# A change to a kernel

A Trainium2 kernel in raw Bass. Each change is traced through the code before it is run; then its result is given, and at the end why.

## The inputs

From the reference program:

~~~python
D_MODEL = 1024
BATCH = 1
SEQ = 256
DEPTH = 1
CHUNK = 64
PLE_DIM = 256
HEAD_DIM = 64
SWA_HEADS = 8
SWA_KV_HEADS = 2
SWA_GROUP = SWA_HEADS // SWA_KV_HEADS
WINDOW = 128
SWA_BLOCK = WINDOW
FOX_HEADS = 8
FOX_BLOCK = 128
D_FF = 4 * D_MODEL
N_BRANCH = 2
RMS_EPS = 1e-6
SWA_Q = SWA_HEADS * HEAD_DIM
SWA_KV = SWA_KV_HEADS * HEAD_DIM
FOX_W = FOX_HEADS * HEAD_DIM
GATE_W = N_BRANCH * D_MODEL
SPLIT_POINTS = tuple(np.cumsum([SWA_Q, SWA_KV, SWA_KV, FOX_W, FOX_W, FOX_W, FOX_HEADS]).tolist())
D_IN = SPLIT_POINTS[-1] + GATE_W
N_HEADS_A = 8
HEAD_DIM_A = 64
ROT_DIM = HEAD_DIM_A // 4
ROPE_THETA = 500000.0
N_HEADS_IDX = 8
HEAD_DIM_IDX = 64
TOPK_MAX = 256
Q_BLOCK = 128
N_HEADS_R = 4
HEAD_DIM_RK = 128
HEAD_DIM_RV = 256
RET_CHUNK = 128
RET_THETA = 10000.0
D_FF_2 = 2816
NORM_EPS = 1e-6
NEG = -1e30
D_IN_2 = sum(SPLIT_SIZES)
_drawn_inputs = setup_inputs
def setup_inputs(seed=0):
    out = dict(first_inputs(seed))
    for name, value in second_inputs(seed + 1).items():
        if name != "x":
            out[name + "_2"] = value
    return out
def setup_inputs(seed=0):
    import zlib
    import numpy as np
    out = dict(_drawn_inputs(seed))
    spreads = {}
    factors = {'g_mix': 6.805,
     'swa_sinks': 8.0,
     'g_mlp': 3.138,
     'g_ple': 132.809,
     'g_final': 2.716,
     'b_ada_2': 4.975,
     'norm1_w_2': 8.0,
     'gn_w_2': 8.0,
     'norm2_w_2': 8.0,
     'final_norm_w_2': 24.104}
    for name, (base, spread) in spreads.items():
        noise = np.random.default_rng([zlib.crc32(name.encode()), seed]).standard_normal(out[name].shape)
        drawn = base * np.exp(spread * noise) if base else spread * noise
        out[name] = __import__('jax').numpy.asarray(drawn.astype(out[name].dtype))
    for name, factor in factors.items():
        out[name] = (out[name] * factor).astype(out[name].dtype)
    return out
~~~

## The kernel

This version passes the check below. Parts that the changes do not touch are left out, as marked.

~~~python
from contextlib import ExitStack
import numpy as np
import concourse.bass as bass
from concourse import mybir
P = 128
F32 = mybir.dt.float32
F32R = mybir.dt.float32r
BF16 = mybir.dt.bfloat16
ALU = mybir.AluOpType
ACT = mybir.ActivationFunctionType
AX = mybir.AxisListType
SEQ = 256
TILES = SEQ // P
D = 1024
KT = D // P
HD = 64
# ... lines 17 to 21 left out
D_FF = 4096
# ... lines 23 to 30 left out
SPLIT = 4
# ... lines 32 to 40 left out
C_UPPER = C_CAUSAL + KEYS
# ... lines 42 to 47 left out
def constants():
# ... lines 49 to 51 left out
    for t, (k0, k1) in enumerate(TILE_KEYS):
        k = np.arange(k1 - k0)[None, :]
        a = q + t * P
        chunk = a // 64 - k // 64
# ... lines 56 to 75 left out
SIGNALS = {
# ... lines 77 to 84 left out
    "units_used": "PE: units' products done, the split slot is free", "last_first_tile": "PE: first tile of rows of a stage's last unit",
# ... lines 86 to 94 left out
    "natT_copied": "DVE: chunks of transposed q, k copied",
    "f_logit": "DVE: logits", "f_act": "ACT: steps of ln(1 + exp(-|f|))", "log_f": "DVE: log of the gates",
    "cum_done": "PE: cumulative sums", "cum_out": "ACT: their copy", "cum_stored": "their copy in DRAM", "bias_in": "cumulative sums on all partitions", "bias_table": "Pool: heads' tables, cumulative sums and causal mask",
    "scores_done": "PE: minus scores", "rmin_done": "DVE: row minima", "exp_done": "ACT: exponentials", "probs_done": "DVE: probabilities",
    "pt_done": "PE: probabilities transposed", "pt_copied": "ACT: their copy", "pv_done": "PE: heads' outputs",
    "aT_hi": "ACT: pairs of heads, upper halves", "aT_lo": "DVE: pairs of heads, lower halves",
    "index_done": "PE: index heads' products", "index_relu": "ACT: their relu", "index_sum": "DVE: heads added", "selected": "DVE: mask of the selected keys",
    "kq_done": "PE: keys by queries", "decayed": "DVE: times the decay", "av_done": "PE: heads' outputs", "gvar": "DVE: variance + eps",
    "grstd": "Pool: rstd of the group norm", "gshift": "DVE: -mean * rstd", "og_done": "ACT: normed heads", "y_gated": "DVE: gated heads' tiles",
    "gr_done": "DVE: silu gates' tiles", "gn_half": "DVE: group norm's weight / 2",
    "gated": "DVE: branches times their gates", "mixed_done": "DVE: merged halves' tiles",
    "hid_minor": "ACT: copies of the minor products of hidden units", "hid_sums": "DVE: hidden units out of their banks", "relu": "ACT: relu tiles", "squared": "ACT: squared tiles", "first_bank": "PE: first of the two banks of a chunk of hidden units", "hid_hi": "ACT: upper halves",
    "hid_lo": "DVE: lower halves", "pT_done": "PE: p transposed", "pT_hi": "ACT: upper half", "pT_lo": "DVE: lower half",
    "pp0_done": "ACT: bank 0 of p's projection copied", "pg_exp": "ACT: tanh of the embedding's gate",
    "c_tanh": "ACT: tanh(c / 2)", "silu_now": "DVE: this tile's silu(c)", "ada_used": "DVE: pieces of w_ada summed",
# ... lines 110 to 116 stand in the diff
    def __init__(self):
        self.slot, self.landed, self.loads = [], [], []
        self.count = [0] * RAW
    def add(self, loads, slot=None):
        u = len(self.slot)
        s = u % RAW if slot is None else slot
        self.count[s] += 16 * len(loads)
        self.slot.append(s)
        self.landed.append(self.count[s])
        self.loads.append(loads)
        return u
    def previous(self, u):
# ... lines 129 to 132 left out
def build(nc, x, p, g_mix, w_in, b_forget, swa_sinks, w_br_swa, w_br_fox, w_mix_out, g_mlp, w_ff1, w_ff2,
# ... lines 134 to 144 left out
    for parts in CH1:
        for kp in range(4):
# ... lines 147 to 149 left out
        for half in range(2):
# ... lines 151 to 153 left out
    for half, kp in SQUARE:
        st.add([(0, 512, pair(w_mix_out[0], kp, 512 * half, 512))])
    U_FF = len(st.slot)
    for kp in range(4):
        st.add([(0, 512, pair(ff1, kp, 0, 512))])
    U_FFL = len(st.slot)
    FF_CHUNKS = D_FF // 512
    for j in range(1, FF_CHUNKS):
        for kp in range(4):
            st.add([(0, 512, pair(ff1, kp, 512 * j, 512))])
        for kk in range(4):
            st.add([(0, 512, wide(ff2, 4 * (j - 1) + kk))])
    U_FFE = len(st.slot)
    for kk in range(4):
        st.add([(0, 512, wide(ff2, 4 * (FF_CHUNKS - 1) + kk))])
    U_PP = len(st.slot)
    for kk in range(2):
        st.add([(0, 512, wide(w_ple_proj[0], kk))])
    U_PG = len(st.slot)
    for half in range(2):
        for kp in range(4):
# ... lines 175 to 178 left out
        for kp in range(4):
            st.add([(0, n, pair(w_in_2, kp, c, n))])
    U_BR2 = len(st.slot)
    for half in range(2):
        for kp in range(2):
            st.add([(0, 512, pair(w_attn_proj_2, kp, 512 * half, 512))])
    U_RP = len(st.slot)
    for half in range(2):
        for kp in range(4):
            st.add([(0, 512, pair(w_ret_proj_2, kp, 512 * half, 512))])
    U_WO = len(st.slot)
    for half, kp in SQUARE:
        st.add([(0, 512, pair(w_out_2, kp, 512 * half, 512))])
    U_FN = len(st.slot)
# ... lines 193 to 205 left out
    U_FNL = U_FN + 4
# ... lines 207 to 211 left out
    with ExitStack() as ctx:
# ... lines 213 to 215 left out
        def sem(name):
            return sems[name]
        raw = sb("raw", [P, RAW, 2, 512])
        w_hi = sb("w_hi", [P, SPLIT, 2, 512], F32R)
        w_lo = sb("w_lo", [P, SPLIT, 2, 512], F32R)
        xT = sb("xT", [P, KT, 2, SEQ], F32R)
        xT_hi, xT_lo = xT[:, :, 0, :], xT[:, :, 1, :]
        sT = sb("sT", [P, KT, 2, SEQ], F32R)
        sT_hi, sT_lo = sT[:, :, 0, :], sT[:, :, 1, :]
# ... lines 225 to 231 left out
        halves = sb("halves", [P, 32])
# ... lines 233 to 245 left out
        upper = cst[:, C_UPPER:C_UPPER + P]
# ... lines 247 to 327 left out
        ffn_hid = z(1024, 2, 2 * 256)
        ffn_act = z(2048, 2, 2 * 256)
        def values(pad):
            return pad[:, :, HD:].rearrange("p t (h d) -> p t h d", d=2 * HD)[:, :, :, 0:HD]
        B = ctx.enter_context(nc.psum_tensor("B", [P, 8, 512], F32))
        landed = [ctx.enter_context(nc.semaphore(f"landed{i}")) for i in range(RAW)]
        hi_done, lo_done, units_used = sem("hi_done"), sem("lo_done"), sem("units_used")
# ... lines 335 to 338 left out
        def _(sp):
            def load(u):
                prev = st.previous(u)
                if prev is not None:
                    sp.wait_ge(lo_done, prev + 1)
# ... lines 344 to 349 left out
            for kk, name in enumerate((sem("first_in"), landed[0])):
# ... lines 351 to 365 left out
            with sp.Fori(1, FF_CHUNKS) as j:
                for r in range(8):
                    sp.wait_ge(lo_done, j * 8 + (U_FFL + r - RAW - 7))
# ... lines 369 to 375 left out
            with sp.Fori(0, (FN_CHUNKS - 1) // 2) as i:
                for q in range(12):
                    u = U_FNL + q
                    j0, e = 1 + q // 6, q % 6
                    sp.wait_ge(lo_done, i * 12 + (u - FFN_RAW + 1))
# ... lines 381 to 390 left out
            for t, c0, n, ready, count in ((0, 0, 512, "y_scaled", 1), (0, 512, 512, "y_scaled", 2), (1, 0, SEQ, "y_scaled", 3),
                                           (1, 512, SEQ, "y_ready", TILES + 1), (1, SEQ, SEQ, "y_scaled", 4), (1, 512 + SEQ, SEQ, "y_ready", TILES + 2)):
                sp.wait_ge(sem(ready), count)
# ... lines 394 to 396 left out
        def _(pool):
# ... lines 398 to 433 left out
            for i, v in enumerate((2, 5)):
                part = ada_acc[0:1, v * D:(v + 1) * D]
                nc.gpsimd.tensor_tensor(part, part, gate_b[0:1, i, :], ALU.add).then_inc(sem("gate_bias_added"), 1)
# ... lines 437 to 467 left out
        def _(act):
# ... lines 469 to 471 left out
                    act.wait_ge(sem("out_gated"), u - U_WO + 1)
# ... lines 473 to 516 left out
            def head_pt(n):
# ... lines 518 to 520 left out
                nc.scalar.activation(probT[:, n % 2, :], B[:, 6, 0:KEYS], ACT.Copy).then_inc(sem("pt_copied"), 1)
            def head_out_hi(m, kt):
                act.wait_ge(sem("pv_done"), 2 * m + 2)
                nc.scalar.activation(sT_hi[:, kt, :], B[:, 7, (m % 2) * SEQ:(m % 2 + 1) * SEQ], ACT.Copy).then_inc(sem("aT_hi"), 1)
# ... lines 525 to 529 left out
            nc.scalar.activation(vec[:, 0:8], B[:, 7, 0:8], ACT.Copy).then_inc(sem("vec_done"), 1)
            act.wait_ge(sem("vec_done"), 1)
            for kk, (bank, x_half) in enumerate(((2, sem("x_hi")), (6, sem("wt_hi")))):
                act.wait_ge((sem("x_T"), sem("wt_done"))[kk], 1)
                nc.scalar.activation(xT_hi[:, kk, :], B[:, bank, 0:SEQ], ACT.Copy,
                                     scale=vec[:, V_GMIX + kk:V_GMIX + kk + 1]).then_inc(x_half, 1)
                if kk == 0:
                    act.wait_ge(sem("first_in"), 16)
                    nc.scalar.activation(w_hi[:, 0, 0, :], raw[:, 0, 0, :], ACT.Copy).then_inc(sem("first_hi"), 1)
            wt[0] = 1
            act.wait_ge(landed[0], 16)
            nc.scalar.activation(w_hi[:, 0, 1, :], raw[:, 0, 1, :], ACT.Copy).then_inc(hi_done, 1)
# ... lines 542 to 544 left out
            for kk, upper_half in enumerate((sem("second_hi"), hi_done)):
                nc.scalar.activation(w_hi[:, 1, kk, :], raw[:, st.slot[1], kk, :], ACT.Copy).then_inc(upper_half, 1)
# ... lines 547 to 556 left out
            for c in range(5):
                split_to(4 * c + 3 + AHEAD)
                if c == 1:
# ... lines 560 to 564 left out
                    nc.scalar.activation(vec[:, 8:], B[:, 7, 8:V_ROWS], ACT.Copy).then_inc(sem("vec_done"), 1)
# ... lines 566 to 591 left out
            for n in range(2 * HEADS + 4):
# ... lines 593 to 602 left out
                if n == 0:
# ... lines 604 to 606 left out
                    nc.scalar.activation(fa, fa, ACT.Exp, scale=-1.0).then_inc(sem("f_act"), 1)
                    act.wait_ge(sem("f_act"), 2)
                    nc.scalar.activation(fa, fa, ACT.Ln, bias=1.0).then_inc(sem("f_act"), 1)
                if n == 1:
                    act.wait_ge(sem("cum_done"), 1)
                    nc.scalar.activation(cum[:, :], B[0:HEADS, 7, 0:KEYS], ACT.Copy).then_inc(sem("cum_out"), 1)
# ... lines 613 to 625 left out
            nc.scalar.activation(ctmp, vec[:, V_C:V_C + 8], ACT.Tanh, scale=0.5).then_inc(sem("c_tanh"), 1)
# ... lines 627 to 631 left out
            def hidden_minor(j_done, chunks):
                for b in range(2):
                    if b == 0:
                        act.wait_ge(sem("first_bank"), chunks)
# ... lines 636 to 639 left out
            def relu2(count):
                for b in range(2):
                    act.wait_ge(sem("hid_sums"), count - 1 + b)
                    nc.scalar.activation(nat[:, 0, b, :], nat[:, 0, b, :], ACT.Relu).then_inc(sem("relu"), 1)
            def square(count):
                for b in range(2):
                    act.wait_ge(sem("relu"), count - 1 + b)
                    nc.scalar.activation(nat[:, 1, b, :], nat[:, 0, b, :], ACT.Square).then_inc(sem("squared"), 1)
            def hidden_hi(b, count):
                act.wait_ge(sem("squared"), count)
                nc.scalar.activation(xT_hi[:, 2 * b:2 * b + 2, :], nat[:, 1, b, :].rearrange("p (k n) -> p k n", k=2),
                                     ACT.Copy).then_inc(sem("hid_hi"), 1)
            split_to(U_FF + 3 + AHEAD)
            for b in range(2):
                if b == 0:
                    act.wait_ge(sem("first_bank"), 1)
# ... lines 656 to 661 left out
            with act.Fori(1, FF_CHUNKS) as j:
                def loop_split(r):
# ... lines 664 to 666 left out
                    nc.scalar.activation(w_hi[:, u % SPLIT, :, :], raw[:, st.slot[u], :, :], ACT.Copy).then_inc(hi_done, 1)
# ... lines 668 to 682 left out
            nc.scalar.activation(xT_hi[:, 4:6, :], B[:, 0, :].rearrange("p (k n) -> p k n", k=2), ACT.Copy).then_inc(sem("pT_hi"), 1)
# ... lines 684 to 688 left out
            nc.scalar.activation(pp0, B[:, 0, :], ACT.Copy).then_inc(sem("pp0_done"), 1)
            def ple_gate(half, t):
                nc.scalar.activation(pg[:, t, 512 * half:512 * half + 512], B[:, 4 + 2 * half + t, :], ACT.Tanh,
                                     scale=half_rstd[:, 1, t:t + 1]).then_inc(sem("pg_exp"), 1)
            def ple_squares(half, t, which=(0, 1)):
                if 0 in which:
                    squares(3, half, sem("h_done"), 9 + 2 * half, tiles=(t,))
                if 1 in which:
                    squares(4, half, sem("hg_done"), 1 + 2 * half, pg, tiles=(t,))
# ... lines 698 to 702 left out
            nc.scalar.activation(ada_rows, B[:, 0, :], ACT.Copy).then_inc(sem("ada_rows_out"), 1)
# ... lines 704 to 720 left out
            def modulate(bank, kt0, a, b, buf, pairs=(0, 1)):
                if 0 in pairs:
# ... lines 723 to 725 left out
                    if modulated[0] > 3:
                        act.wait_ge(sem("affine_lo"), 2 * (modulated[0] - 3))
                v = buf[:, (modulated[0] - 1) % 3, :]
                for pair in pairs:
                    for kk in (2 * pair, 2 * pair + 1):
                        k = kt0 + kk
                        m = nc.scalar.activation(v[:, kk * P:(kk + 1) * P], B[:, bank, kk * P:(kk + 1) * P], ACT.Identity,
                                                 scale=a[:, k:k + 1], bias=b[:, k:k + 1])
# ... lines 734 to 742 left out
            for q in range(60):
# ... lines 744 to 746 left out
                if q == 1:
                    act.wait_ge(sem("gate_sum"), 1)
                    nc.scalar.activation(gate_rows, B[:, 4, :], ACT.Copy).then_inc(sem("gate_rows_out"), 1)
                    act.wait_ge(sem("ada_rows_2"), 1)
                    act.wait_ge(sem("ada_rows_in"), 16)
                    nc.scalar.activation(ada_rows, B[:, 5, :], ACT.Copy).then_inc(sem("ada_rows_out"), 1)
# ... lines 753 to 791 left out
                if q >= 47 and (q - 47) % 3 == 0 and (q - 47) // 3 < R_HEADS:
# ... lines 793 to 796 left out
                    for t in range(TILES):
                        last = nc.scalar.activation(nat[:, i % 2, t, 0:R_DV], B[:, 6 + i % 2, t * R_DV:(t + 1) * R_DV], ACT.Identity,
                                                    scale=grstd[:, i, t:t + 1], bias=gshift[:, i, t:t + 1])
# ... lines 800 to 807 left out
            for half in range(2):
                squares(5, half, sem("h_done"), 13 + half, tiles=(0,))
            split_to(U_FN + 1)
            squares(5, 0, sem("h_done"), 14, tiles=(1,))
# ... lines 812 to 815 left out
            squares(5, 1, sem("h_done"), 15, tiles=(1,))
            split_to(U_FN + 3)
            modulate(5, 0, gate_a2, ada_col[:, 16:24], temp2)
            modulate(7, 4, gate_a2, ada_col[:, 16:24], temp2)
            def ffn_hi(par, count):
                act.wait_ge(sem("ffn_hid"), count)
                nc.scalar.activation(sT_hi[:, 2 * par:2 * par + 2, :], ffn_hid[:, par, :].rearrange("p (k n) -> p k n", k=2),
                                     ACT.Copy).then_inc(sem("ffn_hi"), 1)
            def ffn_minor(par, count, used):
                act.wait_ge(sem("first_bank"), count)
                for i, v in enumerate((ffn_gate, ffn_hid)):
                    if i:
                        act.wait_ge(units_used, used)
                    nc.scalar.activation(v[:, par, :].rearrange("p (k n) -> p k n", k=2), B[:, 2 * i:2 * i + 2, SEQ:2 * SEQ], ACT.Copy)\
                        .then_inc(sem("ffn_minor"), 1)
            def ffn_tanh(par, sums):
# ... lines 832 to 840 stand in the diff
                    per = 64 if len(st.loads[u]) == 2 else 32
                    if q in (4, 5, 10, 11) or last and q in (12, 13):
                        act.wait_ge(sem("down_gated"), i * 4 + {4: 1, 5: 2, 10: 3, 11: 4, 12: 5, 13: 6}[q])
                    else:
                        act.wait_ge(landed[st.slot[u]], i * per + st.landed[u])
                    act.wait_ge(units_used, i * 12 + (u - SPLIT + 1))
                    nc.scalar.activation(w_hi[:, u % SPLIT, :, :], raw[:, st.slot[u], :, :], ACT.Copy).then_inc(hi_done, 1)
# ... lines 848 to 858 stand in the diff
            def scale_out(i, t, c0, n, at):
                nc.scalar.activation(h[:, t, c0:c0 + n], temp[:, i, at:at + n], ACT.Copy, scale=rstd[:, 6, t:t + 1]).then_inc(sem("y_scaled"), 1)
            for t, half in ((0, 0), (0, 1), (1, 0)):
                squares(6, half, sem("h_done"), 18 + t + half, tiles=(t,))
            act.wait_ge(sem("out_weighted"), 2)
            act.wait_ge(sem("rstd_done"), 8)
            scale_out(0, 0, 0, 512, 0)
            act.wait_ge(sem("h_done"), 21)
            act.wait_ge(sem("squares"), squared_so_far[0])
            nc.scalar.activation(junk[:, 0:SEQ], h[:, 1, 512:512 + SEQ], ACT.Square, scale=D ** -0.5,
                                 accum_out=sq[:, 6, 1, 1:2]).then_inc(sem("squares"), 1)
            scale_out(1, 0, 512, 512, 0)
# ... lines 871 to 875 left out
        def _(dve):
# ... lines 877 to 882 left out
            def split_to(u_last):
                for u in range(done[0], u_last + 1):
                    dve.wait_ge(hi_done, u + 1)
                    n = spans(u)
                    nc.vector.tensor_tensor(w_lo[:, u % SPLIT, :, 0:n], raw[:, st.slot[u], :, 0:n],
                                            w_hi[:, u % SPLIT, :, 0:n].bitcast(F32), ALU.subtract).then_inc(lo_done, 1)
# ... lines 889 to 904 left out
            def mean_square_of(k, t, count):
                dve.wait_ge(sem("squares"), count)
                nc.vector.scalar_tensor_tensor(ms[:, k, t:t + 1], sq[:, k, 0, t:t + 1], EPS, sq[:, k, 1, t:t + 1], ALU.add,
                                               ALU.add).then_inc(sem("ms_done"), 1)
            def mean_square(k, count):
                dve.wait_ge(sem("squares"), count)
# ... lines 911 to 950 left out
            def head_out_lo(m, kt):
                dve.wait_ge(sem("aT_hi"), m + 1)
                nc.vector.tensor_tensor(sT_lo[:, kt, :], B[:, 7, (m % 2) * SEQ:(m % 2 + 1) * SEQ],
                                        sT_hi[:, kt, :].bitcast(F32), ALU.subtract).then_inc(sem("aT_lo"), 1)
# ... lines 955 to 965 left out
            for kk, (x_upper, x_lower, upper_half, lower_half) in enumerate(((sem("x_hi"), sem("x_lo"), sem("first_hi"), sem("first_lo")),
                                                                             (sem("wt_hi"), sem("wt_lo"), hi_done, lo_done))):
                dve.wait_ge(x_upper, 1)
                nc.vector.scalar_tensor_tensor(xT_lo[:, kk, :], B[:, (2, 6)[kk], 0:SEQ], vec[:, V_GMIX + kk:V_GMIX + kk + 1],
                                               xT_hi[:, kk, :].bitcast(F32), ALU.mult, ALU.subtract).then_inc(x_lower, 1)
                dve.wait_ge(upper_half, 1)
                nc.vector.tensor_tensor(w_lo[:, 0, kk, :], raw[:, 0, kk, :], w_hi[:, 0, kk, :].bitcast(F32),
                                        ALU.subtract).then_inc(lower_half, 1)
# ... lines 974 to 976 left out
            for kk, (upper_half, lower_half) in enumerate(((sem("second_hi"), sem("second_lo")), (hi_done, lo_done))):
                dve.wait_ge(upper_half, 1 + kk)
                nc.vector.tensor_tensor(w_lo[:, 1, kk, :], raw[:, st.slot[1], kk, :], w_hi[:, 1, kk, :].bitcast(F32),
                                        ALU.subtract).then_inc(lower_half, 1)
# ... lines 981 to 993 left out
            def qk_columns(chunk, banks, dst, root, units=None):
                for b, bank in enumerate(banks):
                    v = nat[:, 0, b, :].rearrange("p (k n) -> p k n", k=2)
                    if b == 0:
                        dve.wait_ge(sem("evac_part"), chunk + 1)
                    else:
                        dve.wait_ge(sem("evac"), chunk + 3)
                    nc.vector.tensor_tensor(v, B[:, bank:bank + 2, 0:SEQ], v, ALU.add).then_inc(sem("qk_sums"), 1)
                    dve.wait_ge(sem("qk_sums"), 2 * chunk + b + 1)
# ... lines 1003 to 1027 left out
            for n in range(2 * HEADS + 4):
                if n == 0:
                    dve.wait_ge(sem("f_act"), 3)
                    nc.vector.scalar_tensor_tensor(lf, fz, 0.0, fa, ALU.min, ALU.subtract).then_inc(sem("log_f"), 1)
# ... lines 1032 to 1047 left out
            def merge(half, count):
                for t in range(TILES):
                    dve.wait_ge(sem("gated"), count + t + 1)
# ... lines 1051 to 1099 left out
            def hidden_lo(i, count):
                    dve.wait_ge(sem("hid_hi"), count)
                    nc.vector.tensor_tensor(xT_lo[:, 2 * i:2 * i + 2, :], nat[:, 1, i, :].rearrange("p (k n) -> p k n", k=2),
                                            xT_hi[:, 2 * i:2 * i + 2, :].bitcast(F32), ALU.subtract).then_inc(sem("hid_lo"), 1)
            def hidden_sums(count):
                for b in range(2):
                    v = nat[:, 0, b, :].rearrange("p (k n) -> p k n", k=2)
                    dve.wait_ge(sem("hid_minor"), count + b)
# ... lines 1108 to 1110 left out
            with dve.Fori(1, FF_CHUNKS) as j:
# ... lines 1112 to 1114 left out
                for r in range(AHEAD, 8 + AHEAD):
                    u = U_FFL + r
                    dve.wait_ge(hi_done, j * 8 + (u - 7))
                    nc.vector.tensor_tensor(w_lo[:, u % SPLIT, :, :], raw[:, st.slot[u], :, :],
                                            w_hi[:, u % SPLIT, :, :].bitcast(F32), ALU.subtract).then_inc(lo_done, 1)
# ... lines 1120 to 1132 left out
            nc.vector.tensor_tensor(xT_lo[:, 4:6, :], B[:, 0, :].rearrange("p (k n) -> p k n", k=2), xT_hi[:, 4:6, :].bitcast(F32),
                                    ALU.subtract).then_inc(sem("pT_lo"), 1)
# ... lines 1135 to 1182 left out
            def split_modulated(t, kt0, buf, pairs=(0, 1)):
# ... lines 1184 to 1186 left out
                rows = slice(t * P, (t + 1) * P)
                v = buf[:, i % 3, :].rearrange("p (k n) -> p k n", k=4)
                for pair in pairs:
# ... lines 1190 to 1192 left out
                    nc.vector.tensor_tensor(xT_lo[:, k:k + 2, rows], v[:, 2 * pair:2 * pair + 2, :], xT_hi[:, k:k + 2, rows].bitcast(F32),
                                            ALU.subtract).then_inc(sem("affine_lo"), 1)
# ... lines 1195 to 1222 left out
            def rotate(x1, x2, cos, sin, shape):
# ... lines 1224 to 1231 left out
                nc.vector.tensor_tensor(x2, v[2], x2, ALU.add).then_inc(sem("roped"), 1)
# ... lines 1233 to 1335 left out
            def merge2(half, count):
                for t in range(TILES):
                    dve.wait_ge(sem("gated"), count + t + 1)
                    nc.vector.tensor_tensor(nat[:, half, t, :], gates2[0, half][:, t, :], gates2[1, half][:, t, :], ALU.add)\
                        .then_inc(sem("mixed_done"), 1)
            def gate_out(units):
                for i in units:
# ... lines 1343 to 1345 left out
                    nc.vector.tensor_tensor(v, v, gate_b[:, 0:1, 512 * half:512 * half + 512].to_broadcast([P, 2, 512]), ALU.mult)\
                        .then_inc(sem("out_gated"), 1)
# ... lines 1348 to 1392 left out
            split_modulated(1, 0, temp2, (0,))
            split_modulated(1, 0, temp2, (1,))
            split_to(U_FN + 2)
            split_modulated(1, 4, temp2, (0,))
            split_to(U_FN + 3)
            split_modulated(1, 4, temp2, (1,))
            def ffn_lo(par, count):
                dve.wait_ge(sem("ffn_hi"), count)
                nc.vector.tensor_tensor(sT_lo[:, 2 * par:2 * par + 2, :], ffn_hid[:, par, :].rearrange("p (k n) -> p k n", k=2),
                                        sT_hi[:, 2 * par:2 * par + 2, :].bitcast(F32), ALU.subtract).then_inc(sem("ffn_lo"), 1)
            def ffn_hidden(par, count, minor):
                for i, v in enumerate((ffn_gate, ffn_hid)):
# ... lines 1405 to 1418 stand in the diff
                    dve.wait_ge(hi_done, i * 12 + (u + 1))
                    nc.vector.tensor_tensor(w_lo[:, u % SPLIT, :, :], raw[:, st.slot[u], :, :],
                                            w_hi[:, u % SPLIT, :, :].bitcast(F32), ALU.subtract).then_inc(lo_done, 1)
                def gate_down(q):
                    u = U_FNL + q
                    dve.wait_ge(landed[st.slot[u]], i * (64 if len(st.loads[u]) == 2 else 32) + st.landed[u])
                    v = raw[:, st.slot[u], :, :]
                    nc.vector.tensor_tensor(v, v, gate_b[:, 1, :].rearrange("p (h n) -> p h n", h=2), ALU.mult).then_inc(sem("down_gated"), 1)
                for half in range(2):
                    for q in range(FFN_AHEAD, 4 + FFN_AHEAD):
                        ffn_split(6 * half + q)
                        if q < 4:
# ... lines 1431 to 1437 stand in the diff
                        ffn_split(6 * half + 5 + FFN_AHEAD)
                    else:
                        ffn_split(6 * half + 5 + FFN_AHEAD)
                        ffn_lo(1 - half, i * 2 + (half + 2))
            with dve.Fori(0, FN_LAST) as i:
                ffn_two_chunks(i, False)
            ffn_two_chunks(FN_LAST, True)
            def add_out(t, half, bank, c0=0, n=512):
                v = h[:, t, 512 * half + c0:512 * half + c0 + n]
                nc.vector.tensor_tensor(v, B[:, bank, 0:n], v, ALU.add).then_inc(sem("h_done"), 1)
            def weight_out(i, t, half):
                dve.wait_ge(sem("h_done"), 18 + i)
# ... lines 1450 to 1454 left out
            for half in range(2):
                dve.wait_ge(sem("ffn_out"), half + 1)
# ... lines 1457 to 1459 left out
            dve.wait_ge(sem("ffn_out"), 3)
            add_out(1, 0, 5)
            weight_out(2, 1, 0)
            for piece in range(2):
                dve.wait_ge(sem("ffn_out"), 4 + piece)
# ... lines 1465 to 1471 left out
            for piece in range(2):
                cols = slice(512 + SEQ * piece, 512 + SEQ * (piece + 1))
# ... lines 1474 to 1476 left out
        def _(pe):
# ... lines 1478 to 1481 left out
            def unit_pair(u, xh, xl, kt0, banks, first, last, n=None):
                n = spans(u) if n is None else n
                s = u % SPLIT
                for kk in range(2):
                    for t in range(TILES):
                        rows = slice(t * P, (t + 1) * P)
# ... lines 1488 to 1490 left out
            def rows_of(t):
                return slice(t * P, (t + 1) * P)
            def unit_pair_lows_last(u, xh, xl, kt0, banks, last):
# ... lines 1494 to 1498 left out
                for lows in ("weights", "rows") if last else ("rows", "weights"):
                    if lows == "rows":
                        pe.wait_ge(sem("wt_lo"), u + 1)
                    else:
                        pe.wait_ge(lo_done, u + 1)
                    for kk in range(2):
                        for t in range(TILES):
                            if lows == "rows":
                                m = nc.tensor.matmul(B[:, banks[t], :], xl[:, kt0 + kk, rows_of(t)], w_hi[:, s, kk, :], start=False,
                                                     stop=last and kk == 1)
                            else:
                                m = nc.tensor.matmul(B[:, banks[t], :], xh[:, kt0 + kk, rows_of(t)], w_lo[:, s, kk, :], start=False, stop=False)
                m.then_inc(units_used, 1)
            def unit_T(u, xh, xl, kt0, banks, first, last):
                s = u % SPLIT
                for i in range(4):
                    bank, c0 = banks[i // 2], SEQ * (i % 2)
                    cols = slice(i * P, (i + 1) * P)
                    for kk in range(2):
                        o, xk, xlk = B[:, bank, c0:c0 + SEQ], xh[:, kt0 + kk, :], xl[:, kt0 + kk, :]
                        nc.tensor.matmul(o, w_hi[:, s, kk, cols], xk, start=first and kk == 0 and i % 2 == 0, stop=False)
                        nc.tensor.matmul(o, w_hi[:, s, kk, cols], xlk, start=False, stop=False)
                        m = nc.tensor.matmul(o, w_lo[:, s, kk, cols], xk, start=False, stop=last and kk == 1 and i % 2 == 1)
# ... lines 1522 to 1531 stand in the diff
                        nc.tensor.matmul(B[:, i, :], w_hi[:, s, kk, cols], x2[:, kt0 + kk, :, :].rearrange("p e n -> p (e n)"),
                                         start=first and kk == 0, stop=False)
                    for kk in range(2):
                        m = nc.tensor.matmul(B[:, i, SEQ:2 * SEQ], w_lo[:, s, kk, cols], x2[:, kt0 + kk, 0, :], start=False,
                                             stop=last and kk == 1)
                    if last and i == 1:
                        m.then_inc(sem("first_bank"), 1)
                m.then_inc(units_used, 1)
            def unit_T2_banks(u, x2, kt0, banks, first, last):
                s = u % SPLIT
                for i in range(4):
                    cols = slice(i * P, (i + 1) * P)
                    for kk in range(2):
                        nc.tensor.matmul(B[:, banks[i], :], w_hi[:, s, kk, cols], x2[:, kt0 + kk, :, :].rearrange("p e n -> p (e n)"),
                                         start=first and kk == 0, stop=False)
                    for kk in range(2):
                        m = nc.tensor.matmul(B[:, banks[i], SEQ:2 * SEQ], w_lo[:, s, kk, cols], x2[:, kt0 + kk, 0, :], start=False,
                                             stop=last and kk == 1)
                m.then_inc(units_used, 1)
            def unit_rows(u, xh, xl, kt0, t, bank, first, last):
                s, n = u % SPLIT, spans(u)
                rows = slice(t * P, (t + 1) * P)
                for kk in range(2):
# ... lines 1555 to 1580 stand in the diff
                    rows = slice(t * P, (t + 1) * P)
                    for kk in range(2):
                        m = mm3(B[:, banks[t], :], xh[:, kt0 + kk, rows], xl[:, kt0 + kk, rows], w_hi[:, s, kk, :], w_lo[:, s, kk, :],
                                False, kk == 1)
                    m.then_inc(units_used if t else sem("last_first_tile"), 1)
            def unit_wide(u, xh, xl, kt, banks, first, last, closed=None):
                s = u % SPLIT
                for t in range(TILES):
                    rows = slice(t * P, (t + 1) * P)
                    for half in range(2):
                        m = mm3(B[:, banks[t][half], :], xh[:, kt, rows], xl[:, kt, rows], w_hi[:, s, half, :], w_lo[:, s, half, :],
                                first, last or banks[t][half] == closed)
                m.then_inc(units_used, 1)
            def transposes(banks, src, name, nk=2):
                for i, b in enumerate(banks):
                    for kk in range(nk):
                        for t in range(TILES):
                            m = nc.tensor.transpose(B[:, b, kk * SEQ + t * P:kk * SEQ + (t + 1) * P], src(t, 2 * i + kk), ident)
                    m.then_inc(sem(name), 1)
# ... lines 1600 to 1618 left out
            def pair_scores(n, qT, keys, opens, name):
                for t, (k0, k1) in enumerate(TILE_KEYS):
                    for odd in range(2):
                        rows = slice(odd * HD, (odd + 1) * HD)
# ... lines 1623 to 1637 left out
            for c in range(5):
                banks = (2 * (c % 2), 2 * (c % 2) + 1)
                for kp in range(4):
# ... lines 1641 to 1652 left out
                    if u == 1:
                        for kk, (upper_half, lower_half) in enumerate(((sem("second_hi"), sem("second_lo")), (hi_done, lo_done))):
# ... lines 1655 to 1667 left out
                    elif c in (2, 3):
                        pe.wait_ge(lo_done, u + 1)
                        unit_T2_banks(u, xT, 2 * kp, ((0, 1, 6, 7), (2, 3, 4, 5))[c - 2], kp == 0, kp == 3)
                    elif u:
                        pe.wait_ge(lo_done, u + 1)
                        unit_pair(u, xT_hi, xT_lo, 2 * kp, banks, kp == 0, kp == 3)
                    else:
                        for kk, (x_upper, upper_half, x_lower, lower_half) in enumerate((
                                (sem("x_hi"), sem("first_hi"), sem("x_lo"), sem("first_lo")), (sem("wt_hi"), hi_done, sem("wt_lo"), lo_done))):
# ... lines 1677 to 1708 left out
            for n in range(2 * HEADS + 4):
# ... lines 1710 to 1712 left out
                if n < 16:
# ... lines 1714 to 1717 left out
                    pe.wait_ge(lo_done, u + 1)
                    unit_pair(u, xT_hi, xT_lo, 2 * kp, (2 * (c % 2), 2 * (c % 2) + 1), kp == 0, kp == 3)
                else:
# ... lines 1721 to 1726 left out
                    pe.wait_ge(lo_done, u + 1)
# ... lines 1728 to 1746 left out
                if n == 1:
# ... lines 1748 to 1753 left out
                    nc.tensor.matmul(B[0:HEADS, 7, SEQ:KEYS], lf[:, 1, :], upper, start=False, stop=True).then_inc(sem("cum_done"), 1)
# ... lines 1755 to 1757 left out
            for i in range(4):
                u = U_BR + 4 + i
                pe.wait_ge(lo_done, u + 1)
# ... lines 1761 to 1766 left out
            for i, (half, kp) in enumerate(SQUARE):
# ... lines 1768 to 1771 left out
                pe.wait_ge(lo_done, U_MO + i + 1)
# ... lines 1773 to 1782 left out
            for kp in range(4):
                u = U_FF + kp
                pe.wait_ge(sem("wt_lo"), 8 + kp + 1)
                pe.wait_ge(lo_done, u + 1)
# ... lines 1787 to 1791 left out
            def hidden_chunk(j, opens):
                for r in range(4):
                    pe.wait_ge(lo_done, j * 8 + (U_FFL + r - 7))
                    unit_T2(U_FFL + r, sT, 2 * r, r == 0, r == 3, "relu", j * 2 - 1 if r == 0 else None)
                for r in range(4):
                    if r % 2 == 0:
                        pe.wait_ge(sem("hid_lo"), j * 2 - (1 if r == 0 else 0))
                    pe.wait_ge(lo_done, j * 8 + (U_FFL + r - 3))
# ... lines 1800 to 1805 left out
            for r in range(4):
                if r % 2 == 0:
                    pe.wait_ge(sem("hid_lo"), 2 * FF_CHUNKS - 1 + r // 2)
                pe.wait_ge(lo_done, U_FFE + r + 1)
                unit_wide(U_FFE + r, xT_hi, xT_lo, r, acc, False, r == 3)
            pe.wait_ge(sem("pT_lo"), 1)
            for r in range(2):
                pe.wait_ge(lo_done, U_PP + r + 1)
# ... lines 1814 to 1822 left out
            for kp in range(4):
                pe.wait_ge(sem("wt_lo"), 12 + (kp + 1 if kp else 2))
                pe.wait_ge(lo_done, U_PG + kp + 1)
# ... lines 1826 to 1830 left out
            for kp in range(4):
                pe.wait_ge(lo_done, U_PG + 4 + kp + 1)
                m = unit_rows(U_PG + 4 + kp, sT_hi, sT_lo, 2 * kp, 0, 6, kp == 0, kp == 3)
            m.then_inc(sem("last_first_tile"), 1)
            for kp in range(4):
                unit_rows(U_PG + 4 + kp, sT_hi, sT_lo, 2 * kp, 1, 7, kp == 0, kp == 3).then_inc(units_used, 1)
# ... lines 1837 to 1852 left out
            for kp in range(4):
# ... lines 1854 to 1857 left out
                pe.wait_ge(sem("affine_lo"), kp + 1)
                pe.wait_ge(lo_done, U_IN2 + kp + 1)
                unit_rows(U_IN2 + kp, xT_hi, xT_lo, 2 * kp, 0, 0, kp == 0, kp == 3)
            for kp in range(4):
                pe.wait_ge(sem("affine_lo"), 4 + kp + 1)
                unit_rows(U_IN2 + kp, xT_hi, xT_lo, 2 * kp, 1, 1, kp == 0, kp == 3).then_inc(units_used, 1)
            NAT_T = {10: (4, (6, 7), 2), 11: (5, (4,), 1), 15: (6, (6, 7), 2), 19: (7, (6, 7), 2), 27: (8, (6, 7), 2), 31: (9, (6, 7), 2)}
            for q in range(4, 60):
# ... lines 1866 to 1871 left out
                pe.wait_ge(lo_done, u + 1)
# ... lines 1873 to 1934 left out
            for i in range(4):
# ... lines 1936 to 1938 left out
                pe.wait_ge(lo_done, u + 1)
                unit_pair(u, sT_hi, sT_lo, 2 * (i % 2), ((2, 3), (0, 1))[i // 2], i % 2 == 0, i % 2 == 1)
            for i in range(8):
# ... lines 1942 to 1944 left out
                pe.wait_ge(lo_done, u + 1)
# ... lines 1946 to 1949 left out
            for i, (half, kp) in enumerate(SQUARE[0:4]):
                if half == 0:
                    pe.wait_ge(sem("wt_lo"), 20 + kp + 1)
                pe.wait_ge(lo_done, U_WO + i + 1)
# ... lines 1954 to 1957 left out
            for t in range(TILES):
                for i, (half, kp) in enumerate(SQUARE[4:8], 4):
# ... lines 1960 to 1964 left out
                    if t == 0:
                        if half == 0:
                            pe.wait_ge(sem("wt_lo"), 20 + kp + 1)
                        pe.wait_ge(lo_done, u + 1)
                    m = unit_rows(u, sT_hi, sT_lo, 2 * kp, t, 4 + 2 * half + t, False, kp == 3)
                    if t:
                        m.then_inc(units_used, 1)
                    elif kp == 3:
                        m.then_inc(sem("last_first_tile"), 1)
            for kp in range(4):
                if kp == 3:
                    pe.wait_ge(sem("h_done"), 16)
                    pe.wait_ge(sem("rstd_id"), 4)
# ... lines 1978 to 1993 stand in the diff
                        u = U_FNL + 6 * half + e
# ... lines 1995 to 2003 stand in the diff
            with pe.Fori(1, FN_LAST) as i:
                two_chunks(i, False)
            two_chunks(FN_LAST, False, True)
            pe.wait_ge(sem("ffn_lo"), FN_CHUNKS)
            pe.wait_ge(lo_done, U_FNE + 1)
            for t in range(TILES):
                rows = slice(t * P, (t + 1) * P)
                for half in range(2):
                    own = t == 1 and half == 1
                    for piece in range(2 if own else 1):
                        n = SEQ if own else 2 * SEQ
                        cols = slice(SEQ * piece, SEQ * piece + n)
                        for e in range(2):
                            k = (U_FNE + e) % SPLIT
                            o = B[:, piece if own else acc[t][half], 0:n]
                            if t == 0 and half == 0 and e == 1:
# ... lines 2020 to 2022 left out
                                pe.wait_ge(lo_done, U_FNE + 2)
# ... lines 2024 to 2027 left out
                        m.then_inc(sem("ffn_out"), 1)
# ... lines 2029 to 2047 left out
~~~

## The check

Each version is built for the chip and then run in the instruction-level simulator with its race detector on. The run must end, and the outputs must be finite and agree with the reference within bounds. A version can fail by a data race, a semaphore race, a deadlock, NaN or inf, wrong values, a read of memory that it has not written, or a refusal by the build. The simulator fills memory that was never written with NaN and refuses most reads of bytes that still belong to an earlier tile.

## Change 1, to the kernel above

~~~diff
--- before.py
+++ after.py
@@ -110,7 +110,7 @@
     "gate_bias_added": "Pool: gates' bias", "gate_b_in": "gates on all partitions", "gate_sum": "PE: half the gates, summed over the partitions", "gate_rows_out": "ACT: their copy",
     "ada_rows": "PE: the first norm's shift and scale summed over the partitions", "ada_rows_2": "PE: the second norm's", "ada_rows_out": "ACT: their copy", "ada_cols": "PE: as columns",
     "mod_1": "DVE: columns of the first norm", "mod_2": "DVE: columns of the second norm",
-    "ffn_minor": "ACT: copies of the minor products of a chunk's gate and up part", "ffn_sums": "DVE: a chunk's gate (odd counts) and up part (even) out of their banks", "ffn_tanh": "ACT: tanh(gate / 2)", "ffn_silu": "DVE: twice silu", "ffn_hid": "DVE: twice the hidden units",     "ffn_hi": "ACT: upper halves", "ffn_lo": "DVE: lower halves", "ffn_out": "PE: the output's banks", "out_gated": "DVE: units of w_out times the gate's columns", "down_gated": "DVE: units of w_ffn_down times the gate's columns", "y_scaled": "ACT: parts of the output scaled",
+    "first_rows": "PE: tiles of rows of the second feed-forward's first chunk", "first_evac": "DVE: their hidden units, the bank is free", "first_T": "PE: that chunk transposed", "ffn_minor": "ACT: copies of the minor products of a chunk's gate and up part", "ffn_sums": "DVE: a chunk's gate (odd counts) and up part (even) out of their banks", "ffn_tanh": "ACT: tanh(gate / 2)", "ffn_silu": "DVE: twice silu", "ffn_hid": "DVE: twice the hidden units",     "ffn_hi": "ACT: upper halves", "ffn_lo": "DVE: lower halves", "ffn_out": "PE: the output's banks", "out_gated": "DVE: units of w_out times the gate's columns", "down_gated": "DVE: units of w_ffn_down times the gate's columns", "y_scaled": "ACT: parts of the output scaled",
     "out_weighted": "DVE: a part of the residual times final_norm_w_2",
 }
 class Stream:
@@ -832,9 +832,11 @@
                 act.wait_ge(sem("ffn_sums"), sums)
                 nc.scalar.activation(ffn_act[:, par, :], ffn_gate[:, par, :], ACT.Tanh, scale=0.5).then_inc(sem("ffn_tanh"), 1)
             split_to(U_FN + 3 + FFN_AHEAD)
-            ffn_minor(0, FF_CHUNKS + 1, U_FN + 4)
-            ffn_tanh(0, 1)
-            ffn_hi(0, 1)
+            for t in range(TILES):
+                act.wait_ge(sem("first_rows"), t + 1)
+                nc.scalar.activation(ffn_act[:, 0, SEQ * t:SEQ * (t + 1)], B[:, t, 0:SEQ], ACT.Tanh, scale=0.5).then_inc(sem("ffn_tanh"), 1)
+            act.wait_ge(sem("first_T"), 1)
+            nc.scalar.activation(sT_hi[:, 0:2, :], B[:, 4, :].rearrange("p (k n) -> p k n", k=2), ACT.Copy).then_inc(sem("ffn_hi"), 1)
             def ffn_two_chunks(i, last):
                 def ffn_split(q):
                     u = U_FNL + q
@@ -848,11 +850,11 @@
                 for half in range(2):
                     for q in range(FFN_AHEAD, 4 + FFN_AHEAD):
                         ffn_split(6 * half + q)
-                    ffn_minor(1 - half, i * 2 + (FF_CHUNKS + half + 2), i * 12 + (U_FNL + 6 * half + 4))
-                    ffn_tanh(1 - half, i * 4 + (2 * half + 3))
+                    ffn_minor(1 - half, i * 2 + (FF_CHUNKS + half + 1), i * 12 + (U_FNL + 6 * half + 4))
+                    ffn_tanh(1 - half, i * 4 + (2 * half + 1))
                     for q in range(4 + FFN_AHEAD, 6 + FFN_AHEAD):
                         ffn_split(6 * half + q)
-                    ffn_hi(1 - half, i * 2 + (half + 2))
+                    ffn_hi(1 - half, i * 2 + (half + 1))
             with act.Fori(0, FN_LAST) as i:
                 ffn_two_chunks(i, False)
             ffn_two_chunks(FN_LAST, True)
@@ -1405,14 +1407,21 @@
                     v = v[:, par, :].rearrange("p (k n) -> p k n", k=2)
                     dve.wait_ge(sem("ffn_minor"), minor + i)
                     nc.vector.tensor_tensor(v, B[:, 2 * i:2 * i + 2, 0:SEQ], v, ALU.add).then_inc(sem("ffn_sums"), 1)
-                dve.wait_ge(sem("ffn_tanh"), count)
+                dve.wait_ge(sem("ffn_tanh"), count + 1)
                 a = ffn_act[:, par, :]
                 nc.vector.scalar_tensor_tensor(a, a, 1.0, ffn_gate[:, par, :], ALU.add, ALU.mult).then_inc(sem("ffn_silu"), 1)
-                dve.wait_ge(sem("ffn_silu"), count)
+                dve.wait_ge(sem("ffn_silu"), count + 1)
                 nc.vector.tensor_tensor(ffn_hid[:, par, :], ffn_hid[:, par, :], a, ALU.mult).then_inc(sem("ffn_hid"), 1)
             split_to(U_FN + 3 + FFN_AHEAD)
-            ffn_hidden(0, 1, 1)
-            ffn_lo(0, 1)
+            for t in range(TILES):
+                a = ffn_act[:, 0, SEQ * t:SEQ * (t + 1)]
+                dve.wait_ge(sem("ffn_tanh"), t + 1)
+                nc.vector.scalar_tensor_tensor(a, a, 1.0, B[:, t, 0:SEQ], ALU.add, ALU.mult).then_inc(sem("ffn_silu"), 1)
+                dve.wait_ge(sem("ffn_silu"), t + 1)
+                nc.vector.tensor_tensor(ffn_hid[:, 0, SEQ * t:SEQ * (t + 1)], B[:, t, SEQ:2 * SEQ], a, ALU.mult).then_inc(sem("first_evac"), 1)
+            dve.wait_ge(sem("ffn_hi"), 1)
+            nc.vector.tensor_tensor(sT_lo[:, 0:2, :], B[:, 4, :].rearrange("p (k n) -> p k n", k=2), sT_hi[:, 0:2, :].bitcast(F32),
+                                    ALU.subtract).then_inc(sem("ffn_lo"), 1)
             def ffn_two_chunks(i, last):
                 def ffn_split(q):
                     u = U_FNL + q
@@ -1431,7 +1440,7 @@
                             gate_down(6 * half + q + 2)
                         elif last and half:
                             gate_down(6 * half + q + 2)
-                    ffn_hidden(1 - half, i * 2 + (half + 2), i * 4 + (2 * half + 3))
+                    ffn_hidden(1 - half, i * 2 + (half + 2), i * 4 + (2 * half + 1))
                     ffn_split(6 * half + 4 + FFN_AHEAD)
                     if last and half:
                         ffn_lo(1 - half, i * 2 + (half + 2))
@@ -1522,10 +1531,13 @@
                     if last and i == 1:
                         m.then_inc(sem("first_bank"), 1)
                 m.then_inc(units_used, 1)
-            def unit_T2(u, x2, kt0, first, last, sums=None, free=None):
+            def unit_T2(u, x2, kt0, first, last, sums=None, free=None, order=range(4)):
                 s = u % SPLIT
-                for i in range(4):
-                    if free is not None and i % 2 == 0:
+                for i in order:
+                    if sums == "first_evac":
+                        if i < 2:
+                            pe.wait_ge(sem(sums), i + 1)
+                    elif free is not None and i % 2 == 0:
                         pe.wait_ge(sem(sums), free + i // 2)
                     cols = slice(i * P, (i + 1) * P)
                     for kk in range(2):
@@ -1555,26 +1567,16 @@
                     m = mm3(B[:, bank, 0:n], xh[:, kt0 + kk, rows], xl[:, kt0 + kk, rows], w_hi[:, s, kk, 0:n], w_lo[:, s, kk, 0:n],
                             first and kk == 0, last and kk == 1)
                 return m
-            def unit_T2_first(u, x2, kt0, first):
+            def rows_by_upper(u, kt0, t, first):
                 s = u % SPLIT
-                for i in range(4):
-                    cols = slice(i * P, (i + 1) * P)
-                    for kk in range(2):
-                        nc.tensor.matmul(B[:, i, :].rearrange("p (e n) -> p e n", e=2)[:, :, 0:P], w_hi[:, s, kk, cols],
-                                         x2[:, kt0 + kk, :, 0:P], start=first and kk == 0, stop=False)
-            def unit_T2_second(u, x2, kt0, last, tiles=range(4)):
+                for kk in range(2):
+                    for i, rows in enumerate((xT_hi, xT_lo)):
+                        nc.tensor.matmul(B[:, t, :], rows[:, kt0 + kk, rows_of(t)], w_hi[:, s, kk, :], start=first and kk == 0 and i == 0, stop=False)
+            def rows_by_lower(u, kt0, t, last):
                 s = u % SPLIT
-                for i in tiles:
-                    cols = slice(i * P, (i + 1) * P)
-                    for kk in range(2):
-                        nc.tensor.matmul(B[:, i, :].rearrange("p (e n) -> p e n", e=2)[:, :, P:2 * P], w_hi[:, s, kk, cols],
-                                         x2[:, kt0 + kk, :, P:2 * P], start=False, stop=False)
-                        m = nc.tensor.matmul(B[:, i, SEQ:2 * SEQ], w_lo[:, s, kk, cols], x2[:, kt0 + kk, 0, :], start=False,
-                                             stop=last and kk == 1)
-                    if last and i == 1:
-                        m.then_inc(sem("first_bank"), 1)
-                if 3 in tiles:
-                    m.then_inc(units_used, 1)
+                for kk in range(2):
+                    m = nc.tensor.matmul(B[:, t, :], xT_hi[:, kt0 + kk, rows_of(t)], w_lo[:, s, kk, :], start=False, stop=last and kk == 1)
+                return m
             def last_unit(u, xh, xl, kt0, banks):
                 s = u % SPLIT
                 for t in range(TILES):
@@ -1978,16 +1980,23 @@
                     normed_rows(h, 1, (5, 7))
                 pe.wait_ge(sem("affine_lo"), 8 + kp + 1)
                 pe.wait_ge(hi_done, U_FN + kp + 1)
-                unit_T2_first(U_FN + kp, xT, 2 * kp, kp == 0)
+                rows_by_upper(U_FN + kp, 2 * kp, 0, kp == 0)
             for kp in range(2):
                 pe.wait_ge(sem("affine_lo"), 12 + kp + 1)
+                rows_by_upper(U_FN + kp, 2 * kp, 1, kp == 0)
                 pe.wait_ge(lo_done, U_FN + kp + 1)
-                unit_T2_second(U_FN + kp, xT, 2 * kp, False)
-            for tiles in ((0, 1), (2, 3)):
-                for kp in (2, 3):
-                    pe.wait_ge(sem("affine_lo"), 12 + kp + 1)
-                    pe.wait_ge(lo_done, U_FN + kp + 1)
-                    unit_T2_second(U_FN + kp, xT, 2 * kp, kp == 3, tiles)
+                for t in range(TILES):
+                    m = rows_by_lower(U_FN + kp, 2 * kp, t, False)
+                m.then_inc(units_used, 1)
+            for kp in (2, 3):
+                pe.wait_ge(lo_done, U_FN + kp + 1)
+                m = rows_by_lower(U_FN + kp, 2 * kp, 0, kp == 3)
+            m.then_inc(sem("first_rows"), 1)
+            for kp in (2, 3):
+                pe.wait_ge(sem("affine_lo"), 12 + kp + 1)
+                rows_by_upper(U_FN + kp, 2 * kp, 1, False)
+                m = rows_by_lower(U_FN + kp, 2 * kp, 1, kp == 3)
+                m.then_inc(units_used, 1)
             def two_chunks(i, opens, last=False):
                 for half in range(2):
                     for e in range(6):
@@ -1995,9 +2004,14 @@
                         if e == 4:
                             pe.wait_ge(sem("ffn_lo"), i * 2 + (half + 1))
                         pe.wait_ge(lo_done, i * 12 + (u + 1))
-                        if e < 4:
-                            unit_T2(u, xT, 2 * e, e == 0, e == 3, "ffn_sums", i * 4 + (2 * half + 1) if e == 0 else None)
-                        else:
+                        if opens and half == 0 and e == 0:
+                            unit_T2(u, xT, 0, True, False, "first_evac", None, (2, 3, 0, 1))
+                        elif e < 4:
+                            unit_T2(u, xT, 2 * e, e == 0, e == 3, "ffn_sums", i * 4 + (2 * half - 1) if e == 0 else None)
+                        if opens and half == 0 and e == 1:
+                            pe.wait_ge(sem("first_evac"), TILES)
+                            transposes((4,), lambda t, k: ffn_hid[:, 0, t * SEQ + k * P:t * SEQ + (k + 1) * P], "first_T")
+                        if e >= 4:
                             unit_wide(u, sT_hi, sT_lo, 2 * half + e - 4, acc, opens and half == 0 and e == 4, False,
                                       7 if last and half and e == 5 else None)
             two_chunks(0, True)
~~~

### Trace

1. The hunks, in order.
- SIGNALS: adds the names `first_rows`, `first_evac`, `first_T`.
- ACT prologue of the second feed-forward: `ffn_minor/ffn_tanh/ffn_hi` for chunk 0 give way to a tanh per tile of rows out of banks 0 and 1, then a copy of bank 4 into `sT_hi[:, 0:2]`.
- ACT `ffn_two_chunks`: the counts for `first_bank`, `ffn_sums` and `ffn_hid` fall by 1, 2 and 1.
- DVE `ffn_hidden`: the waits on `ffn_tanh` and `ffn_silu` become `count + 1`.
- DVE prologue: per-tile silu and product into `ffn_hid[:, 0]`, then `sT_lo` from bank 4.
- DVE loop: the `minor` argument falls by 2.
- PE `unit_T2`: gains `order` and a `first_evac` branch.
- PE: `unit_T2_first/second` become `rows_by_upper/lower`, writing banks 0 and 1.
- PE driver for U_FN..U_FN+3: new loops, with `first_rows` and `units_used` increments.
- PE `two_chunks`: a special first unit, the transposes into bank 4, and `free` lowered by 2.

2. New names. Only the printed hunks can mention `first_rows`, `first_evac` and `first_T`, because they are new and an omitted line is unchanged. Every increment and wait of the three is therefore on the page, which makes their counts decidable.

3. Shapes of the new layout. `rows_by_upper` uses `rows[:, kt0 + kk, rows_of(t)]` as the stationary operand (128 x 128) and `w_hi[:, s, kk, :]` as the moving one (512 columns). The output `B[:, t, :]` is [128, 512] fp32, exactly one 2 KiB bank. `start` is set only on the first matmul for kp 0, kk 0, i 0, and so once per bank. DVE uses columns 0:256 as gate and 256:512 as up, and stores 256 hidden columns per tile into `ffn_hid[:, 0, SEQ * t:...]`. The transpose source `t * SEQ + k * P` goes to `B[:, 4, kk * SEQ + t * P...]`, so bank 4 holds hidden block k by 256 tokens, which is what `sT_hi[:, 0:2, :]` expects. Layout is consistent.

4. Bank 4. Does the transpose overwrite live data, or do the accumulators overwrite it early? The earlier users of banks 4 to 7 are w_out and the normed rows. Tile 0's normed-row lines are left out; tile 1's modulated rows come from banks 5 and 7. The PE waits on `affine_lo` 8+ and 12+ come after the modulation. Afterwards `unit_wide` opens `acc` only after `pe.wait_ge(sem("ffn_lo"), i * 2 + (half + 1))`, value 1, and DVE's `ffn_lo` is the last reader of bank 4, itself after `ffn_hi` 1. This use is ordered.

5. Banks 0 and 1 after the rows. ACT reads bank t, then DVE waits `ffn_tanh` t + 1, reads the gate columns, waits `ffn_silu` t + 1, reads the up columns and increments `first_evac`. PE, in order 2, 3, 0, 1, waits `first_evac` 1 before i = 0 and 2 before i = 1. The reads and the overwrite of each bank are ordered, provided that the counts are reached.

6. Loop counts, first trip (i = 0, half = 0).
- `first_bank`: the first feed-forward gives FF_CHUNKS = 8; the second's chunk 0 no longer adds one; chunk 1 gives 9, and ACT waits 8 + 0 + 1 = 9.
- `units_used`: ACT waits U_FNL + 4, the unit count after chunk 1.
- `ffn_minor`: DVE waits 1, then 2. `ffn_sums`: ACT waits 1.
- `ffn_tanh`: the prologue would give 2, chunk 1 gives 3; DVE has count 2, plus 1 = 3.
- `ffn_hid`: chunk 1 gives 1, and ACT waits 1. `ffn_hi` becomes 2, and DVE's `ffn_lo` waits 2.
For half = 1, PE's `free` is 1, so it waits `ffn_sums` 1 and 2, which chunk 1 supplied. For i = 1, half = 0 it waits 3 and 4, from the second chunk. For the last trip the same steps of 4, 2 and 12 hold. The loop arithmetic closes.

7. `units_used` in the PE driver. For kp 0 and 1 the increment stands after the t loop, once each; for kp 2 and 3 it stands inside the last loop, once each. That gives four for U_FN..U_FN+3, as the split slots' waits `u - SPLIT + 1` need.

8. `first_rows`, counted by hand. ACT: `for t in range(TILES): act.wait_ge(sem("first_rows"), t + 1)`, with TILES = 256 // 128 = 2, so it waits for 1 and then for 2. What raises it? After the first `for kp in (2, 3)` loop, at that loop's own indentation level, stands `m.then_inc(sem("first_rows"), 1)`, once: value 1, for tile 0. In the second `for kp in (2, 3)`, which finishes tile 1, the only increment is `m.then_inc(units_used, 1)`, and the next line is `def two_chunks`. `rows_by_upper` and `rows_by_lower` increment nothing. Could the hunk hide a line? Its header says 23 new lines, and the printed lines, from the `normed_rows` line to `for e in range(6):`, number 23. By step 2 no omitted line can supply it. The semaphore stops at 1.

9. Following that stop. ACT performs the tanh for t = 0 (`ffn_tanh` 1) and then waits `first_rows` >= 2. DVE evacuates tile 0 (`first_evac` 1) and waits `ffn_tanh` >= 2, which only ACT's second tanh gives. PE enters `two_chunks(0, True)`. Before U_FNL's first product it needs `lo_done` U_FNL + 1; FFN_AHEAD and the splits before the prologue (`split_to(U_FN + 3 + FFN_AHEAD)`) decide whether that is met. If it is, PE does banks 2, 3 and 0 and stops at i = 1 on `first_evac` >= 2; if not, it stops at `lo_done`. Either way, nothing later in PE's stream raises `first_rows`, so the stop on PE does not even matter for ACT.

10. Remaining places. Can an earlier fault come first? New operands are legal: ACT and DVE read PSUM and write SBUF, each DVE instruction has one PSUM tensor input, and PE writes fp32 PSUM. Tile 1's `rows_by_upper` for kp 2 and 3 runs after `affine_lo` 15 and 16; w_lo reads follow `lo_done`. `xT_hi` and `xT_lo` of tile 0 are waited for at 8 + kp + 1. A semaphore never raised to a waited value is no ambiguity between increments, so it is not a semaphore race. No new SBUF tensor appears.

11. Weighing. Layout, banks and loop counts agree, and nothing printed races before the stop. The one defect is certain on every schedule: ACT waits for `first_rows` 2 with only one increment in the program, and DVE and PE then block behind ACT. The forecast is a deadlock at the start of the second feed-forward.

Verdict before the run: it deadlocks (chance of passing: 3 in 100).

### Result

The version deadlocked.

~~~text
DeadlockException: Deadlock detected!
simulate(): machine quiescent with 47 timeline(s) still parked — deadlock:
  core 0 I-1822: parked on SemWait { wait: SyncWait { sync_type: semaphore, id: 223, ant_name: Some("first_rows"), wait_mode: sem_ge_imm, wait_value: Some(2), wait_reg: None }, receive_overhead_ns: 8 }
  core 0 I-3286: parked on SemWait { wait: SyncWait { sync_type: semaphore, id: 228, ant_name: Some("ffn_tanh"), wait_mode: sem_ge_imm, wait_value: Some(2), wait_reg: None }, receive_overhead_ns: 7 }
  core 0 I-6537: parked on SemWait { wait: SyncWait { sync_type: semaphore, id: 224, ant_name: Some("first_evac"), wait_mode: sem_ge_imm, wait_value: Some(2), wait_reg: None }, receive_overhead_ns: 29 }
[cut]
~~~

## Trying a fix

Step 8 found this: I-1822 waits for `first_rows` 2 against one increment; `ffn_tanh` 2 and `first_evac` 2 follow. The matmul that ends tile 1 already raises `units_used`, to U_FN + 4, so ACT can wait for that count without adding an increment.

~~~diff
--- before.py
+++ after.py
@@ -834,5 +834,5 @@
             split_to(U_FN + 3 + FFN_AHEAD)
             for t in range(TILES):
-                act.wait_ge(sem("first_rows"), t + 1)
+                act.wait_ge(units_used if t else sem("first_rows"), U_FN + 4 if t else 1)
                 nc.scalar.activation(ffn_act[:, 0, SEQ * t:SEQ * (t + 1)], B[:, t, 0:SEQ], ACT.Tanh, scale=0.5).then_inc(sem("ffn_tanh"), 1)
             act.wait_ge(sem("first_T"), 1)
~~~

The last `rows_by_lower` of tile 1 raises `units_used` to U_FN + 4, the count the old prologue waited for, and later increments follow it on the PE. Tile 0 keeps `first_rows` 1. The tanh, `first_evac` and the transposes can then proceed. The transposes also need U_FNL + 1 split, which likely holds with FFN_AHEAD of 2. A hidden overlap of `ffn_act` with a buffer still in use is the main remaining risk. Chance of passing: 87 in 100.

The patched version passed the check.

The run confirms the repair in the simulator; the patched version was not run on a chip. The patch cures the fault: the matmul that raises `units_used` to U_FN + 4 is the last of tile 1, so no order beyond the need is added and no part of the change is given up. The forecast's FFN_AHEAD of 2 was a guess at a left-out line. The text of `first_rows` in `SIGNALS` still says "tiles of rows", while the signal is raised for tile 0 alone.

## Why change 1 failed

A wait for at least a count can be met only if the program's increments reach that count; here both sides are printed. Before the change, `ffn_minor(0, FF_CHUNKS + 1, U_FN + 4)` waited for `first_bank` and, before its second copy, for `units_used`, and PE raised both. A chip would hang too (not run): the wait can never be met, and the Trainium skill's page on debugging hangs lists unsatisfiable semaphore waits as a cause.

The trace in hindsight. Step 8 decided it, with the hunk's 23 new lines counted so that no line could be hidden; step 2 made that final. Step 9 left open whether PE would stop at `lo_done` or at `first_evac` 2; the message shows `first_evac` 2, so the split of U_FNL was done. Step 4's order on bank 4 rested partly on left-out lines about tile 0's normed rows; the patched version, which keeps those transposes, passes the simulator, and the chip is not run. The counts of step 6 also stand unchanged in that version.

To carry over. When a change adds or alters a wait for a count, count the increments of that semaphore that can run before the wait has passed, and compare them with the waited value, for a wait in a loop on every trip; an increment of another semaphore does not count.
